# A change to a kernel

A Trainium2 kernel in raw Bass. Each change is traced through the code before it is run; then its result is given, and at the end why.

## The inputs

From the reference program:

~~~python
D_MODEL = 1024
BATCH = 1
SEQ = 512
DEPTH = 2
DEC_BATCH = 8
DEC_SEQ = 1
PAST_LEN = 4096
PAGE_SIZE = 128
GLA_HEADS = 4
GLA_DK = 48
GLA_DV = 96
GLA_LOWRANK = 16
GLA_TAU = 16.0
RET_HEADS = 4
RET_DK = 48
RET_DV = 96
ROPE_BASE = 10000.0
HGRN_HEADS = 4
HGRN_DK = 64
HGRN_DV = 64
MIX_WIDTH = GLA_HEADS * GLA_DV + RET_HEADS * RET_DV + HGRN_HEADS * HGRN_DV
IN_SIZES = (GLA_HEADS * GLA_DK, GLA_HEADS * GLA_DK, GLA_HEADS * GLA_DV, GLA_HEADS * GLA_DV, GLA_LOWRANK,
            RET_HEADS * RET_DK, RET_HEADS * RET_DK, RET_HEADS * RET_DV, RET_HEADS * RET_DV,
            HGRN_HEADS * HGRN_DK, HGRN_HEADS * HGRN_DK, HGRN_HEADS * HGRN_DV, HGRN_HEADS * HGRN_DV)
N_IN = sum(IN_SIZES)
CHUNK = 64
PEER_HEADS = 8
PEER_DQ = 256
N_KEYS = 128
N_EXPERTS = N_KEYS * N_KEYS
PEER_TOPK = 16
PEER_BLOCK = 128
PLE_DIM = 256
ALPHA = (2 * DEPTH) ** 0.25
BETA = (8 * DEPTH) ** -0.25
NORM_EPS = 1e-5
kernel_name = 'hymba_gla_retnet_hgrn2_peer_step'
~~~

The reference program's inputs, by name, type and shape:

~~~text
x_prompt: float32 [1, 512, 1024]
x_sample: float32 [8, 1, 1024]
p_prompt: float32 [2, 1, 512, 256]
p_sample: float32 [2, 8, 1, 256]
state_gla: float32 [2, 8, 4, 48, 96]
state_ret: float32 [2, 8, 4, 48, 96]
state_hgrn: float32 [2, 8, 4, 64, 64]
w_in: float32 [2, 1024, 3344]
gla_w_gate: float32 [2, 16, 192]
gla_b_gate: float32 [2, 192]
gla_norm: float32 [2, 4, 96]
ret_norm: float32 [2, 4, 96]
hgrn_lb_logits: float32 [2, 256]
hgrn_norm: float32 [2, 4, 64]
w_out: float32 [2, 1024, 1024]
ln1_g: float32 [2, 1024]
ln1_b: float32 [2, 1024]
ln2_g: float32 [2, 1024]
ln2_b: float32 [2, 1024]
peer_w_q: float32 [2, 1024, 2048]
peer_subkeys: float32 [2, 8, 2, 128, 128]
peer_u: float32 [2, 16384, 1024]
peer_v: float32 [2, 16384, 1024]
ple_proj: float32 [2, 256, 1024]
ple_gate: float32 [2, 1024, 1024]
~~~

## The kernel

This version passes the check below. Parts that the changes do not touch are left out, as marked.

~~~python
import concourse.bass as bass
from concourse import mybir
from contextlib import ExitStack
D, T, NP, NS = 1024, 520, 512, 8
KT = D // 128
HP, HT = 256, 264
CH = 16
NC = HP // CH
CT = 128 // CH
DEPTH = 2
ALPHA = (2 * DEPTH) ** 0.25
EPS = 1e-5
PH, TOPK, NKEY = 8, 16, 128
SLOTS = PH * TOPK
NEXP = NKEY * NKEY
STEPS4 = 4
WID = [128, 128, 128, 128, 8]
# ... lines 18 to 24 stand in the diff
VCOL = [0, 192, 768, 896, 384, 576]
SEQ = [4, 5, 0, 1, 2, 3]
STEPS = [[0, 1], [2, 3], [4, 5, 6, 7], [8, 9, 10, 11], [12, 13, 14, 15], []]
HEADS = {4: [4, 5], 5: [6, 7], 0: [0, 1], 1: [2, 3], 2: [8], 3: [9]}
ORDER = [s for f in SEQ for s in HEADS[f]]
# ... lines 30 to 37 left out
CONSTS = {}
_at = 0
for _n, _w in (("ident", 128), ("perm", 128), ("onesg", 96), ("onesh", 128), ("dmat", 512), ("cos", 520),
               ("sin", 520), ("chunkmask", HT), ("mask16", 8), ("causal", 256), ("rqdec", 256),
# ... lines 42 to 51 left out
ROWS = []
FIRST = {}
STEP_AT = []
for _s in range(STEPS4):
    STEP_AT.append(len(ROWS))
    for _l in range(2):
        FIRST[2 * _s + _l] = len(ROWS)
        ROWS += [("b", 2 * _s + _l, j) for j in range(SLOTS)]
        if _l == 0 and _s % 2:
            FIRST["s", _s // 2] = len(ROWS)
            ROWS += [("s", _s // 2, t) for t in range(NS)]
# ... lines 63 to 68 stand in the diff
         3: ("e3", 1, 1, [2, 4]), 4: ("e4", 1, 1, [3])}
BEFORE = [[], [0], [1], [2]]
MIXED = [1, 2, 3, None]
AFTER = [[], [], [], [3]]
# ... lines 73 to 94 left out
def gate_no(e, c, n):
    tiles = EMBED[e][3]
    return 4 * (X_NO[e, tiles[0]] - 1) + c * len(tiles) + tiles.index(n)
# ... lines 98 to 102 left out
def mixer_stages(s):
# ... lines 104 to 110 left out
    for i, f in enumerate(SEQ):
# ... lines 112 to 118 left out
        before = HEADS[SEQ[i - 1]] if i else []
        out += [(("c", s, h), 3.6 * w) for h in before + (HEADS[f] if i == 5 else [])]
# ... lines 121 to 138 left out
def _spread(stages, first, last):
    total = sum(w for _, w in stages)
# ... lines 141 to 144 left out
for _key, _ in mixer_stages(0):
# ... lines 146 to 150 left out
for _s in range(STEPS4):
# ... lines 152 to 154 left out
    _lead = LAG + 1 if BEFORE[_s] else 30
    _spread(_own, STEP_AT[_s] + _lead, STEP_AT[_s] + (196 if MIXED[_s] is not None else 70))
    for _e in AFTER[_s]:
        _spread(embedding_stages(_e), FIRST[2 * _s + 1] + LAG + 3, FIRST[2 * _s + 1] + 100)
SEARCH = {}
def _searches(g, ticks):
    for i in range(PH * 4):
        SEARCH.setdefault(ticks[i], []).append((g, i // 4, i % 4))
SEARCHED_FIRST = 2
for _i in range((PH - SEARCHED_FIRST) * 4):
    SEARCH.setdefault(6 + _i, []).append((0, SEARCHED_FIRST + _i // 4, _i % 4))
for _s in range(STEPS4):
    _a = STEP_AT[_s] + (30 if _s == 0 else 0)
    _searches(2 * _s + 1, [_a + i * (1 if _s == 0 else 2) for i in range(PH * 4)])
    if _s + 1 < STEPS4:
        _last = STEP_AT[_s + 1] - 4
        _ticks, _t = [], 0
        for _i in range(PH * 4):
            _from = TICK["s", _s + 1, _i // 8] + 2
            _t = max(_t + 1, _from)
            _ticks.append(max(_t, _last - (PH * 4 - _i) * 2))
        for _i in range(PH * 4 - 2, -1, -1):
# ... lines 177 to 179 left out
for _L in range(DEPTH):
    _a = STEP_AT[2 * _L + 1] + 66
# ... lines 182 to 184 left out
_order = [x for t in sorted(SEARCH) for x in SEARCH[t]]
assert all(x[-1] == 0 or y[:-1] + (y[-1] + 1,) == x for y, x in zip(_order, _order[1:]))
_blocks = [x for x in _order if x[0] != "s"]
assert _blocks == sorted(_blocks)
for _s in range(3):
    assert max(t for t in SEARCH if (2 * _s + 1, 7, 3) in SEARCH[t]) <= TICK["b", _s + 1, 0]
# ... lines 191 to 197 stand in the diff
    fp32, i32, u32 = mybir.dt.float32, mybir.dt.int32, mybir.dt.uint32
    ALU = mybir.AluOpType
    ACT = mybir.ActivationFunctionType
    AX = mybir.AxisListType
    ctx = ExitStack()
    with ctx:
        def sb(name, *shape, dt=fp32):
            return ctx.enter_context(nc.sbuf_tensor(name, list(shape), dt))
        X = sb("X", 128, 5, D)
        XT = sb("XT", 128, KT, HT)
        C = sb("C", 128, NCONST)
        WR = sb("WR", 128, SLOTW, WSLOT)
        SM = sb("SM", 128, NSMALL)
        LB = sb("LB", 128, 16)
        ST = sb("ST", 128, 5, 16)
# ... lines 213 to 219 stand in the diff
                n *= d
            v = R[:, at:at + n]
            if len(dims) == 1:
                return v
            names = "abcde"[:len(dims)]
            return v.rearrange(f"p ({' '.join(names)}) -> p {' '.join(names)}",
                               **{names[i]: dims[i] for i in range(1, len(dims))})
        Z = view(0, 16, HT)
        OT = view(4224, 10, HT)
        V = view(6864, 3, D)
        P = view(9936, 2, 4, NC, CH)
# ... lines 231 to 245 stand in the diff
        RS = sb("RS", 128, HT)
        DEC = sb("DEC", 128, 4, NC + NS)
# ... lines 248 to 255 stand in the diff
        BEST = sb("BEST", 128, TOPK)
        CI = sb("CI", 128, TOPK, dt=u32)
        CAB = sb("CAB", 128, 2, TOPK, dt=u32)
        ABF = sb("ABF", 128, 2, TOPK)
# ... lines 260 to 267 stand in the diff
        EFS = sb("EFS", 128, 2, TOPK)
        GQ = sb("GQ", 128, 2, TOPK)
        SQS = sb("SQS", 128, 2, 2)
        IDXS = sb("IDXS", 128, NS, dt=i32)
# ... lines 272 to 277 left out
        DB = [ctx.enter_context(nc.psum_tensor(f"D{i}", [128, 512], fp32)) for i in range(2)]
        SCP = ctx.enter_context(nc.psum_tensor("SCP", [128, 512], fp32))
        Y = ctx.enter_context(nc.psum_tensor("Y", [128, D], fp32))
        BANKS = {"A": A, "D": DB}
        SCSUM = SCP[SCROWS, 0:HP].rearrange("p (c j) -> p c j", j=CH)
        SCB = sb("SCB", 128, 2, CH, 2)
        sems = {n: ctx.enter_context(nc.semaphore(n)) for n in SIGNALS + DMASIGNALS}
# ... lines 285 to 288 left out
        v_fetched = [ctx.enter_context(nc.semaphore(f"v_fetched{i}")) for i in range(RV)]
        s_stored = [ctx.enter_context(nc.semaphore(f"s_stored{i}")) for i in range(2)]
        block = ctx.enter_context(nc.Block())
        def const(name, rows=128):
            at, n = CONSTS[name]
            return C[0:rows, at:at + n]
        ident = const("ident")
        iota16 = const("iota")
        JOB, COUNT = {}, {"A": 0, "D": 0}
# ... lines 298 to 338 left out
        def _(pe):
# ... lines 340 to 356 left out
            def turn(kind, s, n, at, rings):
                w = WID[n]
                for kg in range(2):
                    b = bank(rings[kg], kind, s, n, kg)
                    for k in range(4):
                        last = nc.tensor.transpose(b[:, k * w:(k + 1) * w],
                                                   X[0:w, n, (4 * kg + k) * 128:(4 * kg + k + 1) * 128],
                                                   ident[0:w, 0:w])
                    done(last, kind, s, n, kg)
            def mixer(s):
# ... lines 367 to 396 left out
                for i in range(4):
# ... lines 398 to 408 left out
                    for r in ROTATED[i]:
                        wait_emptied(pe, "z", s, FEATURES.index(("rq0", "rq1", "rk0", "rk1")[r]))
# ... lines 411 to 413 left out
                def score_step(step):
# ... lines 415 to 419 left out
                    at, _ = CONSTS["headsel"]
# ... lines 421 to 426 left out
                def mean_squares(hd):
                    rows = 96 if hd < 8 else 128
                    pe.wait_ge(sems["sq_ready"], 10 * s + ORDER.index(hd) + 1)
# ... lines 430 to 432 left out
                for i, f in enumerate(SEQ):
                    q, k = (8 + f, 4 + f) if f < 4 else (8 + f, 10 + f)
                    before = heads_before(i)
# ... lines 436 to 509 left out
                    if hf:
                        wait_emptied(pe, "dls", s, f, 1)
                        for h in range(2):
                            _, r0, rows = oplace(f, h)
# ... lines 514 to 536 left out
                    for h in range(2):
# ... lines 538 to 541 left out
                        _, r0, rows = oplace(f, h)
# ... lines 543 to 545 left out
                        for n in range(2):
                            chunks = [c for c in range(128 // step) if n or c or hf]
                            last = nc.tensor.matmul(b[r0:r0 + rows, n * 128:(n + 1) * 128], V[:, n, vcols(f, h)],
                                                    SCT[:, h, n, :], start=True, stop=not chunks)
                            for c in chunks:
                                g = n * (128 // step) + c
                                if g == 0:
                                    state = CAR[r, f, 0:rows]
                                else:
                                    state = S[r, g - 1, 0:rows] if f < 4 else SR[r, g - 1, 0:rows]
                                cols = slice(g * step, (g + 1) * step)
                                last = nc.tensor.matmul(b[r0:r0 + rows, cols], state, Z[r, q, cols],
# ... lines 558 to 566 left out
                for c in range(4):
                    yield "mix", s, c
                    wt = weights("wout", s, c).rearrange("p (s n) -> p s n", s=10)
                    for n, l in zip(tiles, range(3)):
                        b = bank("D", "mix", s, c, n)
                        for hd in EARLY + LATE:
# ... lines 573 to 576 left out
                            rows = 96 if hd < 8 else 128
                            last = nc.tensor.matmul(b[0:WID[n], 0:256], OT[0:rows, hd, l * 128:l * 128 + WID[n]],
                                                    wt[0:rows, hd, :], start=(hd == EARLY[0]), stop=(hd == LATE[-1]))
# ... lines 580 to 583 left out
                for l, n in enumerate(tiles):
# ... lines 585 to 587 left out
                for c in range(4):
# ... lines 589 to 607 left out
                    if hf:
                        b = bank("A", "s", s, c, 2)
                        for j in range(4):
                            r0 = 32 * ((2 * c + j // 2) % 4)
                            last = nc.tensor.matmul(b[r0:r0 + NS, (j % 2) * 128:(j % 2 + 1) * 128],
                                                    QT[:, (4 * c + j) % 8, HP:HT], sub[:, j, :],
# ... lines 614 to 616 left out
            def embedding(e):
# ... lines 618 to 624 left out
                for c in range(4):
                    for n in tiles:
                        yield "pg", e, c, n
                        l, w = TILES[EMBED[e][2]].index(n), WID[n]
# ... lines 629 to 640 left out
                        b = bank("D", "pp", e, c, n)
                        for k in range(2):
                            last = nc.tensor.matmul(b[0:w, 0:256], PT[:, k, l * 128:l * 128 + w], wp[:, k, :],
                                                    start=(k == 0), stop=(k == 1))
                        done(last, "pp", e, c, n)
# ... lines 646 to 658 stand in the diff
                    scaled, rows, end = WS8[:, j, :], NS, NS
                pe.wait_ge(v_fetched[v % RV], 16 * (v // RV + 1))
                for half in range(2):
                    c = slice(half * 512, (half + 1) * 512)
                    last = nc.tensor.matmul(Y[0:rows, c], scaled, GV[:, v % RV, c], start=(j == 0),
                                            stop=(j == end - 1))
                last.then_inc(sems["v_used"], 1)
# ... lines 666 to 668 left out
            for t in range(NTICK):
                if t < NROW and ROWS[t][0] == "s":
                    j = ROWS[t][2]
                    for half in range(2):
                        b = bank("D", "xb", ROWS[t][1], j, half)
                        done(nc.tensor.matmul(b[:, :], ident[0:NS, j:j + 1].to_broadcast([NS, 128]),
                                              X[0:NS, 4, half * 512:(half + 1) * 512],
                                              start=True, stop=True), "xb", ROWS[t][1], j, half)
                for L in range(DEPTH):
                    if t == SAMPLE_TURN[L]:
                        pe.wait_ge(sems["sample_known"], L + 1)
                        b = bank("D", "et", L)
                        for what, at in ((EFS, 0), (GQ, NS)):
                            for hq in range(4):
                                r = slice(32 * hq, 32 * hq + NS)
                                last = nc.tensor.matmul(b[32 * hq:32 * hq + 32, at:at + NS],
                                                        what[r, :, :].rearrange("p g k -> p (g k)"), ident[r, r],
                                                        start=True, stop=True)
                        done(last, "et", L)
                if t >= LAG:
                    accumulate(t - LAG)
# ... lines 690 to 693 left out
        def _(sp):
            sp.dma_start(C[:, :], consts).then_inc(sems["consts_loaded"], 16)
            sp.dma_start(X[:, 0:4, :], x_in[0:NP].rearrange("(n p) d -> p n d", p=128)) \
                .then_inc(sems["consts_loaded"], 16)
            sp.dma_start(X[0:NS, 4, :], x_in[NP:T]).then_inc(sems["consts_loaded"], 16)
# ... lines 699 to 705 left out
            def norm(L, which):
                for j in range(2):
                    sp.dma_start(LNP[:, j, :], lnp[L, 2 * which + j:2 * which + j + 1, :].to_broadcast([128, D])) \
# ... lines 709 to 754 left out
            def norm_of_embedding(e, after):
                _, L, hf, _ = EMBED[e]
                sp.wait_ge(sems["x1_ready"], X1_NO[after, TILES[after % 2][-1]])
                norm(L, 1)
                sp.dma_start(PT[:, :, 0:WIDTH[hf]], ptab[L, :, :, hf * HP:hf * HP + WIDTH[hf]]) \
                    .then_inc(sems["pt_loaded"], 16)
            def outputs(e):
                for n in EMBED[e][3]:
                    sp.wait_ge(sems["sg_used"], embedded(e, n))
                    w = WID[n]
                    sp.dma_start(y_out[n * 128:n * 128 + w], X[0:w, n, :]).then_inc(sems["y_stored"], 16)
# ... lines 766 to 776 left out
            sp.dma_start(PT[:, :, :], ptab[1, :, :, HP:T]).then_inc(sems["pt_loaded"], 16)
# ... lines 778 to 787 left out
        def _(pool):
            def mixer(s):
                hf = s % 2
                w = WIDTH[hf]
                def differences(step):
# ... lines 793 to 796 left out
                    b = Z[:, f, 0:HP].rearrange("p (c i) -> p c i", i=CH)
# ... lines 798 to 803 left out
                def squares(hd):
                    rows, t = 96 if hd < 8 else 128, ORDER.index(hd)
# ... lines 806 to 809 left out
                    nc.gpsimd.tensor_tensor(roots(hd)[0:rows, 0:w], OT[0:rows, hd, 0:w], OT[0:rows, hd, 0:w],
                                            ALU.mult).then_inc(sems["sq_ready"], 1)
                def gated(hd):
                    rows = 96 if hd < 8 else 128
                    pool.wait_ge(sems["on_scaled"], 10 * s + ORDER.index(hd) + 1)
                    wait_emptied(pool, "g", s, hd)
                    nc.gpsimd.tensor_tensor(OT[0:rows, hd, 0:w], OT[0:rows, hd, 0:w], Z[0:rows, ZGATE[hd], 0:w],
                                            ALU.mult).then_inc(sems["on_ready"], 1)
# ... lines 818 to 849 left out
                    squares(hd)
                for hd in HEADS[SEQ[-1]]:
                    gated(hd)
            def embedding(e):
# ... lines 854 to 860 stand in the diff
                kind, g, j = ROWS[i]
                if kind == "b" and j % TOPK == 0:
                    pool.wait_ge(sems["idx_ready"], PH * g + j // TOPK + 1)
                if kind == "s" and j == 0:
                    pool.wait_ge(sems["sample_idx"], g + 1)
# ... lines 866 to 874 stand in the diff
            work.run(-1)
# ... lines 876 to 884 stand in the diff
        def _(act):
            def emptied(ins, *name):
                ins.then_inc(free[JOB[name][0]], 1)
            def from_turn(kind, s, n, l, kg):
                w = WID[n]
                b = wait_full(act, kind, s, n, kg)
                emptied(nc.scalar.activation(XT[:, 4 * kg:4 * kg + 4, l * 128:l * 128 + w],
                                             b[:, 0:4 * w].rearrange("p (k t) -> p k t", k=4), ACT.Copy),
                        kind, s, n, kg)
            def rstd(no, n):
# ... lines 895 to 898 left out
                nc.scalar.activation(ST[0:w, n, 15:16], ST[0:w, n, 14:15], ACT.Exp, scale=-0.5) \
                    .then_inc(sems["rstd_ready"], 1)
            def mixer(s):
                L, hf = divmod(s, 2)
                w, tiles = WIDTH[hf], TILES[hf]
                for l, n in enumerate(tiles):
                    yield "xt", s, l
                    from_turn("xt", s, n, l, 0)
                for m, name in enumerate(FEATURES):
# ... lines 908 to 912 left out
                    if name == "glr":
                        emptied(nc.scalar.activation(T1[0:16, 0, 0:w], b[0:16, 0:w], ACT.Copy), "z", s, m)
                    else:
                        emptied(nc.scalar.activation(Z[:, ZSLOT[name], 0:w], b[:, 0:w], ACT.Copy,
                                                     scale=48 ** -0.5 if name[:2] == "gq" else 1.0), "z", s, m)
                def value(i, l):
                    wd = WID[tiles[l]]
                    b = wait_full(act, "v", s, i, l)
                    emptied(nc.scalar.activation(V[0:wd, l, i * 256:(i + 1) * 256], b[0:wd, 0:256], ACT.Copy),
                            "v", s, i, l)
                for i in range(4):
                    for l in range(len(tiles)):
                        yield "v", s, i, l
                        if l == 0 and i == 0:
                            act.drain()
                            nc.scalar.activation(Z[:, 6:8, 0:w], Z[:, 2:4, 0:w], ACT.Sigmoid, scale=-1.0)
                            nc.scalar.activation(Z[:, 10:12, 0:w], Z[:, 10:12, 0:w], ACT.Silu) \
                                .then_inc(sems["sigm_ready"], 1)
                        if l == 0 and i == 1:
                            act.wait_ge(sems["abs_ready"], s + 1)
                            nc.scalar.activation(T1[:, :, 0:w], T1[:, :, 0:w], ACT.Exp, scale=-1.0)
# ... lines 934 to 936 left out
                        if l == 0 and i == 2:
                            act.wait_ge(sems["hdiff_ready"], s + 1)
                            nc.scalar.activation(T1[:, 0:2, 0:w], T1[:, 0:2, 0:w], ACT.Exp, scale=-1.0)
# ... lines 940 to 942 left out
                        if l == 0 and i == 3:
                            act.wait_ge(sems["b_ready"], s + 1)
                            if hf:
                                nc.scalar.activation(DEC[:, :, NC:NC + NS], Z[:, 0:4, HP:HT], ACT.Exp)
                            nc.scalar.activation(DEC[:, :, 0:NC],
                                                 Z[:, 0:4, 0:HP].rearrange("p f (c i) -> p f c i", i=CH)[:, :, :, CH - 1],
# ... lines 949 to 955 left out
                def head_norms(heads):
                    for hd in heads:
                        rows, r = 96 if hd < 8 else 128, roots(hd)
                        b = wait_full(act, "ms", s, hd)
                        emptied(nc.scalar.activation(r[0:rows, 0:w], b[0:rows, 0:w], ACT.Ln,
                                                     bias=const("eps", rows)), "ms", s, hd)
                    act.drain()
                    for hd in heads:
                        rows, r = 96 if hd < 8 else 128, roots(hd)
                        nc.scalar.activation(r[0:rows, 0:w], r[0:rows, 0:w], ACT.Exp, scale=-0.5) \
                            .then_inc(sems["rms_ready"], 1)
                def output(kind, f, h):
                    c0, c1 = (HP, HT) if kind == "os" else (0, HP)
                    at, r0, rows = oplace(f, h)
                    b = wait_full(act, kind, s, f, h)
                    emptied(nc.scalar.activation(OT[r0:r0 + rows, at, c0:c1], b[r0:r0 + rows, 0:c1 - c0], ACT.Copy),
                            kind, s, f, h)
                yield "rot", s, 3
                pexp(0)
                if s:
                    act.wait_ge(sems["top_read"], PH * (2 * s - 1))
                for i, f in enumerate(SEQ):
# ... lines 978 to 981 left out
                    if f < 4:
                        act.wait_ge(sems["ek_ready"], 4 * s + f + 1)
                        nc.scalar.activation(SCT, SCT, ACT.Exp).then_inc(sems["eq_ready"], 1)
# ... lines 985 to 988 left out
                    if f < 4:
                        for n in range(2):
                            for half in range(2):
                                b = wait_full(act, "dl", s, f, n, half)
                                emptied(nc.scalar.activation(
                                    S[:, n * CT + 4 * half:n * CT + 4 * half + 4, 0:DV[f]],
                                    b[:, 0:384].rearrange("p (c v) -> p c v", c=4)[:, :, 0:DV[f]],
                                    ACT.Copy), "dl", s, f, n, half)
                    else:
                        b = wait_full(act, "rdl", s, f)
                        emptied(nc.scalar.activation(SR, b[:, 0:192].rearrange("p (c v) -> p c v", c=2),
                                                     ACT.Copy), "rdl", s, f)
# ... lines 1001 to 1005 left out
                    if 1 <= i < 5:
# ... lines 1007 to 1010 left out
                        elif s:
                            wait_full(act, "turn", s - 1, 3)
                        nc.scalar.activation(SCCOPY, SCP[SCROWS, 0:HP], ACT.Copy).then_inc(sems["sc_copied"], 1)
# ... lines 1014 to 1019 left out
                    for hd in gates_in(i):
                        yield "c", s, hd
                        rows = 96 if hd < 8 else 128
                        b = wait_full(act, "g", s, hd)
                        emptied(nc.scalar.activation(Z[0:rows, ZGATE[hd], 0:w], b[0:rows, 0:w], ACT.Silu),
# ... lines 1025 to 1034 left out
                for l, n in enumerate(tiles):
                    yield "ln1", s, l
                    rstd(LN_NO["m", s, n], n)
                for l, n in enumerate(tiles):
                    yield "x1t", s, l
                    from_turn("x1t", s, n, l, 0)
                for c in range(4):
                    for m in range(4 * c, 4 * c + 4):
                        yield "q", s, m
                        b = wait_full(act, "q", s, m)
                        emptied(nc.scalar.activation(QT[:, m % 8, 0:w], b[:, 0:w], ACT.Copy), "q", s, m)
                    yield "s", s, c
                    for l in range(2):
                        b = wait_full(act, "s", s, c, l)
                        emptied(nc.scalar.activation(SC[l][:, c * 512:(c + 1) * 512], b[:, :], ACT.Copy),
                                "s", s, c, l)
                    if hf:
                        b = wait_full(act, "s", s, c, 2)
                        for hh in range(2):
                            r = slice(32 * ((2 * c + hh) % 4), 32 * ((2 * c + hh) % 4) + NS)
                            last = nc.scalar.activation(SCS[r, c // 2, :], b[r, 0:256], ACT.Copy)
                        emptied(last, "s", s, c, 2)
            def embedding(e):
# ... lines 1058 to 1061 left out
                for n in tiles:
                    yield "x2t", e, n
                    for kg in range(2):
                        from_turn("x2t", e, n, TILES[EMBED[e][2]].index(n), kg)
                for c in range(4):
                    for n in tiles:
                        yield "pg", e, c, n
                        w = WID[n]
                        no = gate_no(e, c, n)
                        b = wait_full(act, "pg", e, c, n)
                        if no >= 2:
                            act.wait_ge(sems["sg_used"], no - 1)
                        emptied(nc.scalar.activation(SG[0:w, no % 2, :], b[0:w, 0:256], ACT.Sigmoid),
# ... lines 1075 to 1088 stand in the diff
                        if what[3] == 3:
                            L, grp = what[1:3]
                            act.wait_ge(sems["sample_found"], 2 * L + grp + 1)
                            nc.scalar.activation(GQ[:, grp, :], GQ[:, grp, :], ACT.Exp) \
                                .then_inc(sems["sample_gate"], 1)
                    elif what[2] == 3:
# ... lines 1095 to 1101 stand in the diff
                    kind, g, j = ROWS[t - 1]
                    if kind == "b" and j % TOPK == TOPK - 1:
                        act.wait_ge(sems["u_used"], t)
                        c = slice(j + 1 - TOPK, j + 1)
                        nc.scalar.activation(WGT[:, g % 2, c], SCORE[:, g % 2, c], ACT.Gelu) \
                            .then_inc(sems["gelu_ready"], 1)
                    if kind == "s" and j == NS - 1:
                        act.wait_ge(sems["u_used"], t)
# ... lines 1110 to 1115 left out
            for h in range(SEARCHED_FIRST):
                gate(0, h)
            for t in range(NTICK):
                exps(t)
# ... lines 1120 to 1125 stand in the diff
        @block.vector
        def _(dve):
            def emptied(ins, *name):
                ins.then_inc(free[JOB[name][0]], 1)
            def from_turn(kind, s, n, l):
                w = WID[n]
                b = wait_full(dve, kind, s, n, 1)
                emptied(nc.vector.tensor_copy(XT[:, 4:8, l * 128:l * 128 + w],
                                              b[:, 0:4 * w].rearrange("p (k t) -> p k t", k=4)), kind, s, n, 1)
            def statistics(n):
                w = WID[n]
                for j in range(2):
                    nc.vector.bn_stats(ST[0:w, n, 6 * j:6 * j + 6], X[0:w, n, j * 512:(j + 1) * 512])
# ... lines 1139 to 1141 left out
            def normalize(n, no, signal):
                w = WID[n]
                dve.wait_ge(sems["rstd_ready"], no)
                x = X[0:w, n, :]
                nc.vector.tensor_scalar(x, x, ST[0:w, n, 12:13], ST[0:w, n, 15:16], ALU.subtract, ALU.mult)
                dve.drain()
                nc.vector.tensor_tensor(x, x, LNP[0:w, 0, :], ALU.mult)
                dve.drain()
                nc.vector.tensor_tensor(x, x, LNP[0:w, 1, :], ALU.add).then_inc(sems[signal], 1)
            def mixer(s):
                L, hf = divmod(s, 2)
                w, tiles = WIDTH[hf], TILES[hf]
                if hf == 0:
# ... lines 1155 to 1160 left out
                    nc.vector.tensor_scalar(LB[:, 8:10], LB[:, 4:6], -1.0, 1.0, ALU.mult, ALU.add)
# ... lines 1162 to 1164 left out
                for l, n in enumerate(tiles):
# ... lines 1166 to 1168 left out
                for g in range(2):
                    b = wait_full(dve, "ga", s, g)
                    emptied(nc.vector.tensor_scalar(Z[:, g, 0:w], b[:, 0:w], SM[:, g:g + 1], None, ALU.add),
                            "ga", s, g)
                def rotate(r):
                    scale = 1.0 if r < 2 else 48 ** -0.5
                    c = slice(hf * HP, hf * HP + w)
                    z = Z[:, 12 + r, 0:w]
                    b = wait_full(dve, "rot", s, r)
                    emptied(nc.vector.scalar_tensor_tensor(out=ROT[:, 0:w], in0=b[:, 0:w], scalar=scale,
                                                           in1=const("sin")[:, c], op0=ALU.mult, op1=ALU.mult),
                            "rot", s, r)
                    nc.vector.scalar_tensor_tensor(out=z, in0=z, scalar=scale, in1=const("cos")[:, c],
                                                   op0=ALU.mult, op1=ALU.mult)
                    dve.drain()
                    nc.vector.tensor_tensor(z, z, ROT[:, 0:w], ALU.add)
# ... lines 1185 to 1188 left out
                nc.vector.scalar_tensor_tensor(out=T1[:, :, 0:w], in0=Z[:, 0:4, 0:w], scalar=-1.0,
                                               in1=Z[:, 0:4, 0:w], op0=ALU.mult, op1=ALU.max) \
                    .then_inc(sems["abs_ready"], 1)
                for h in range(2):
                    nc.vector.tensor_scalar(Z[:, 6 + h, 0:w], Z[:, 6 + h, 0:w], LB[:, 8 + h:9 + h], None, ALU.mult)
# ... lines 1194 to 1201 left out
                nc.vector.tensor_scalar(Z[:, 0:2, 0:w], Z[:, 0:2, 0:w], 1.0 / 16.0, None, ALU.mult)
                for h in range(2):
                    nc.vector.tensor_scalar(Z[:, 2 + h, 0:w], Z[:, 2 + h, 0:w], LB[:, 12 + h:13 + h], None, ALU.add)
# ... lines 1205 to 1208 left out
                nc.vector.scalar_tensor_tensor(out=T1[:, 0:2, 0:w], in0=T1[:, 0:2, 0:w], scalar=-1.0,
                                               in1=T1[:, 0:2, 0:w], op0=ALU.mult, op1=ALU.max) \
# ... lines 1211 to 1215 left out
                for h in range(2):
                    nc.vector.scalar_tensor_tensor(out=Z[:, 2 + h, 0:w], in0=Z[:, 2 + h, 0:w],
                                                   scalar=LB[:, 10 + h:11 + h], in1=T2[:, h, 0:w],
                                                   op0=ALU.max, op1=ALU.add)
# ... lines 1220 to 1293 left out
                def states(i, f):
# ... lines 1295 to 1302 left out
                    for c in range(0 if hf else 1, count):
                        end = FIN[:, i % 2, 0:v] if hf else CAR[:, f, 0:v]
# ... lines 1305 to 1312 left out
                def head_norm(hd):
                    rows = 96 if hd < 8 else 128
                    o = OT[0:rows, hd, 0:w]
                    dve.wait_ge(sems["rms_ready"], 10 * s + ORDER.index(hd) + 1)
# ... lines 1317 to 1322 left out
                for i, f in enumerate(SEQ):
# ... lines 1324 to 1356 left out
                    if f < 4:
                        dve.wait_ge(sems["eq_ready"], 4 * s + f + 1)
                        nc.vector.tensor_tensor(q, q, qx, ALU.mult)
                        nc.vector.tensor_tensor(k, k, kx, ALU.mult).then_inc(sems["kq_ready"], 1)
# ... lines 1361 to 1397 left out
                for c in range(4):
                    yield "mix", s, c
                    for n in tiles:
                        wd, cc = WID[n], slice(c * 256, (c + 1) * 256)
                        b = wait_full(dve, "mix", s, c, n)
                        emptied(nc.vector.scalar_tensor_tensor(out=X[0:wd, n, cc], in0=X[0:wd, n, cc], scalar=ALPHA,
                                                               in1=b[0:wd, 0:256], op0=ALU.mult, op1=ALU.add),
                                "mix", s, c, n)
                dve.drain()
                for l, n in enumerate(tiles):
                    yield "ln1", s, l
                    statistics(n)
                for l, n in enumerate(tiles):
# ... lines 1411 to 1415 left out
            def embedding(e):
# ... lines 1417 to 1426 left out
                for c in range(4):
                    for n in tiles:
# ... lines 1429 to 1434 left out
                        emptied(nc.vector.tensor_tensor(sg, sg, b[0:w, 0:256], ALU.mult), "pp", e, c, n)
                        dve.drain()
                        nc.vector.tensor_tensor(X[0:w, n, cc], X[0:w, n, cc], sg, ALU.add) \
# ... lines 1438 to 1450 left out
            def top(src, part, gates, place):
                if part < 2:
                    c = slice(part * 8, part * 8 + 8)
                    return best8([src[:, k * NKEY:(k + 1) * NKEY] for k in range(2)], [VV[:, k, c] for k in range(2)],
                                 [II[:, k, c] for k in range(2)], part == 0)
                if part == 2:
                    dve.drain()
                    nc.vector.tensor_copy(IF[:, :, :], II[:, :, :])
                    nc.vector.tensor_tensor(CAND[:, :, :], VV[:, 0, :].unsqueeze(2).to_broadcast([128, 16, 16]),
                                            VV[:, 1, :].unsqueeze(1).to_broadcast([128, 16, 16]), ALU.add)
                    cand = CAND[:, :, :].rearrange("p a b -> p (a b)")
                    for c in (slice(0, 8), slice(8, 16)):
                        last = best8([cand], [BEST[:, c]], [CI[:, c]], c.start == 0)
                    return last
                dve.drain()
                nc.vector.tensor_scalar(gates, BEST[:, :], BEST[:, 0:1], None, ALU.subtract)
                nc.vector.tensor_single_scalar(CAB[:, 0], CI[:, :], 4, ALU.logical_shift_right)
                nc.vector.tensor_single_scalar(CAB[:, 1], CI[:, :], 15, ALU.bitwise_and)
                dve.drain()
                nc.vector.tensor_copy(ABF[:, :, :], CAB[:, :, :])
                dve.drain()
                for k in range(2):
                    nc.vector.tensor_tensor(EQT[:, k], ABF[:, k].unsqueeze(2).to_broadcast([128, 16, 16]),
                                            iota16.unsqueeze(1).to_broadcast([128, 16, 16]), ALU.is_equal)
                dve.drain()
                for k in range(2):
                    nc.vector.tensor_tensor(EQT[:, k], EQT[:, k],
                                            IF[:, k, :].unsqueeze(1).to_broadcast([128, 16, 16]), ALU.mult)
                dve.drain()
                nc.vector.tensor_reduce(SEL[:, :, :], EQT[:, :, :, :], AX.X, ALU.add)
                dve.drain()
                nc.vector.scalar_tensor_tensor(out=EF[:, :], in0=SEL[:, 0], scalar=float(NKEY), in1=SEL[:, 1],
                                               op0=ALU.mult, op1=ALU.add)
                dve.drain()
                out, base = place
                return nc.vector.tensor_scalar(out, EF[:, :], float(base), None, ALU.add)
            def search(g, h, part):
# ... lines 1488 to 1495 stand in the diff
                    last.then_inc(sems["idx_ready"], 1)
            def search_samples(L, grp, part):
                if part == 0:
                    wait_emptied(dve, "s", 2 * L + 1, 2 * grp + 1, 2)
                last = top(SCS[:, grp, :], part, GQ[:, grp, :], (EFS[:, grp, :], L * NEXP))
                if part == 3:
                    last.then_inc(sems["sample_found"], 1)
            def sample_weights(L):
                dve.wait_ge(sems["sample_gate"], 2 * L + 2)
                nc.vector.tensor_reduce(SQS[:, 0, :], GQ[:, :, :], AX.X, ALU.add)
# ... lines 1506 to 1508 left out
                nc.vector.tensor_tensor(GQ[:, :, :], GQ[:, :, :], SQS[:, 1, :].unsqueeze(2).to_broadcast([128, 2, TOPK]),
                                        ALU.mult).then_inc(sems["sample_known"], 1)
            def sample_turned(L):
                b = wait_full(dve, "et", L)
                nc.vector.tensor_copy(IDXS[:, :], b[:, 0:NS]).then_inc(sems["sample_idx"], 1)
                emptied(nc.vector.tensor_copy(GATES[:, :], b[:, NS:2 * NS]), "et", L)
            def dot(t):
                kind, g, j = ROWS[t]
                u = GU[:, t % RU, :]
                dve.wait_ge(u_fetched[t % RU], 16 * (t // RU + 1))
                if kind == "b":
                    nc.vector.scalar_tensor_tensor(out=u, in0=u, scalar=1.0, in1=X[:, tile_of(g), :], op0=ALU.mult,
                                                   op1=ALU.mult, accum_out=SCORE[:, g % 2, j:j + 1]) \
                        .then_inc(sems["u_used"], 1)
                    return
                for half in range(2):
                    b = wait_full(dve, "xb", g, j, half)
                    uh = u[:, half * 512:(half + 1) * 512]
                    emptied(nc.vector.scalar_tensor_tensor(out=uh, in0=uh, scalar=1.0, in1=b[:, :], op0=ALU.mult,
                                                           op1=ALU.mult, accum_out=SSH[:, half, j:j + 1]),
                            "xb", g, j, half)
                dve.drain()
                nc.vector.tensor_tensor(SSC[:, j:j + 1], SSH[:, 0, j:j + 1], SSH[:, 1, j:j + 1], ALU.add) \
                    .then_inc(sems["u_used"], 1)
            def weigh(t):
                if not 3 <= t < NROW + 3:
                    return
# ... lines 1536 to 1542 stand in the diff
                    dve.drain()
                    nc.vector.reciprocal(SUM[:, 1:2], SUM[:, 0:1])
                    dve.drain()
                    dve.wait_ge(sems["gelu_ready"], no)
                    nc.vector.scalar_tensor_tensor(out=wgt, in0=gates, scalar=SUM[:, 1:2], in1=wgt, op0=ALU.mult,
                                                   op1=ALU.mult).then_inc(sems["w_ready"], 1)
                if kind == "s" and j == NS - 1:
                    dve.wait_ge(sems["sample_gelu"], g + 1)
                    nc.vector.tensor_tensor(WS[:, :], WS[:, :], GATES[:, :], ALU.mult)
                    dve.drain()
# ... lines 1553 to 1564 stand in the diff
            dve.wait_ge(sems["consts_loaded"], 64)
            nc.vector.tensor_tensor(LB[:, 4:6], LB[:, 0:2], LB[:, 2:4], ALU.max)
            dve.drain()
            nc.vector.tensor_tensor(LB[:, 0:2], LB[:, 0:2], LB[:, 4:6], ALU.subtract)
            nc.vector.tensor_tensor(LB[:, 2:4], LB[:, 2:4], LB[:, 4:6], ALU.subtract).then_inc(sems["small_init"], 1)
            dve.wait_ge(sems["small_init"], 2)
            nc.vector.tensor_tensor(LB[:, 4:6], LB[:, 0:2], LB[:, 2:4], ALU.add)
# ... lines 1572 to 1574 left out
            nc.vector.tensor_tensor(LB[:, 14:16], LB[:, 2:4], LB[:, 6:8], ALU.mult)
            nc.vector.memset(LB[:, 4:6], 0.0)
            nc.vector.memset(SCS[:, :, :], 0.0)
            nc.vector.memset(FIN[:, :, :], 0.0)
            work = Paced(beside(mixer, embedding))
            work.run(-1)
            for h in range(SEARCHED_FIRST):
# ... lines 1582 to 1587 stand in the diff
                    add_experts(t - LAG)
                for what in SEARCH.get(t, []):
                    if what[0] == "s":
                        search_samples(*what[1:])
# ... lines 1592 to 1602 left out
def kernel(x_prompt, x_sample, p_prompt, p_sample, state_gla, state_ret, state_hgrn,
# ... lines 1604 to 1609 left out
    cols = {n: np.zeros((128, w), f32) for n, (_, w) in CONSTS.items()}
    p = np.arange(128)
    cols["ident"][:] = np.eye(128)
# ... lines 1613 to 1615 left out
    cols["mask16"][:] = p[:, None] // CH == np.arange(CT)
# ... lines 1617 to 1621 left out
    cols["chunkmask"][:] = (t[:HT] < HP) & (t[:HT] % CH != 0)
# ... lines 1623 to 1633 left out
    for h in range(4):
        f, rows = h // 2, slice(64 * (h % 2), 64 * (h % 2) + 64)
        dist = i[None, :] - i[:, None]
        cols["dmat"][:, h * 128:(h + 1) * 128] = np.where(dist >= 0, np.exp(gamma[h] * np.maximum(dist, 0)), 0)
        cols["rqdec"][rows, f * 128:(f + 1) * 128] = np.exp(gamma[h] * (i + 1))
        cols["rkdec"][rows, f * 128:(f + 1) * 128] = np.exp(gamma[h] * (127 - i))
        cols["g128"][rows, f] = np.exp(gamma[h] * 128)
        cols["gam"][rows, f] = np.exp(gamma[h])
# ... lines 1642 to 1645 left out
    def pairs(at, width, f):
        out = np.zeros((DEPTH, D, 128), f32)
# ... lines 1648 to 1651 left out
    def wide(at, width, count):
        out = np.zeros((DEPTH, D, 128), f32)
# ... lines 1654 to 1660 left out
    feat = np.concatenate([tiles[n] for n in FEATURES] + [np.zeros((DEPTH, D, 128), f32)], axis=2)
# ... lines 1662 to 1683 left out
    wo = np.zeros((DEPTH, 128, 10, D), f32)
# ... lines 1685 to 1724 left out
~~~

## The check

Each version is built for the chip and then run in the instruction-level simulator with its race detector on. The run must end, and the outputs must be finite and agree with the reference within bounds. A version can fail by a data race, a semaphore race, a deadlock, NaN or inf, wrong values, a read of memory that it has not written, or a refusal by the build. The simulator fills memory that was never written with NaN and refuses most reads of bytes that still belong to an earlier tile.

## Change 1, to the kernel above

~~~diff
--- before.py
+++ after.py
@@ -18,7 +18,7 @@
 TILES = [[0, 1], [2, 3, 4]]
 WIDTH = [HP, HT]
 RU, RV = 5, 5
-NDIAG = 8
+NDIAG = 6
 LAG = 24
 AHEAD = 4
 DV = [96, 96, 64, 64, 96, 96]
@@ -63,6 +63,20 @@
 NROW = len(ROWS)
 STEP_AT.append(NROW)
 NTICK = NROW + LAG
+TAIL = NROW - LAG
+def by_vector(v):
+    kind, _, j = ROWS[v]
+    if kind == "s" or not 4 <= j < SLOTS - 1:
+        return False
+    return j % 4 == 2 if v < STEP_AT[3] else v >= TAIL and j % 2 == 0
+VEC = [by_vector(v) for v in range(NROW)]
+VEC_NO = [sum(VEC[:v + 1]) for v in range(NROW)]
+PE_NO = [v + 1 - VEC_NO[v] for v in range(NROW)]
+DIAGONALS = [v for v in range(NROW) if ROWS[v][0] == "b" and not VEC[v]]
+DIAG_NO = {v: k for k, v in enumerate(DIAGONALS)}
+SHARED = sorted({ROWS[v][1] for v in range(NROW) if VEC[v]})
+def groups_before(v):
+    return len({r[:2] for r in ROWS[:v]})
 def tile_of(g):
     return (g // 2 % 2) * 2 + g % 2
 EMBED = {0: ("e0", 0, 0, [0, 1]), 1: ("e1", 0, 1, [2, 3, 4]), 2: ("e2", 1, 0, [0, 1]),
@@ -191,7 +205,7 @@
 SIGNALS = """sigm_ready abs_ready log1p_ready hdiff_ready hlog_ready b_ready dec_ready eq_ready ek_ready kq_ready
 diff_ready min_ready pexp_ready p_ready p_used sc_copied sct_ready km_ready s_ready z_ready sq_ready
 rms_ready on_scaled on_ready mv_ready rstd_ready x1_ready x2_ready sg_used lb_ready small_init
-u_used v_used idx_ready top_read gate_ready gelu_ready w_ready diag_ready y_read
+u_used v_used v_added sum_begun idx_ready top_read gate_ready gelu_ready w_ready diag_ready y_read
 sample_found sample_gate sample_known sample_idx sample_gelu sample_w""".split()
 DMASIGNALS = "consts_loaded small_loaded lnp_loaded pt_loaded ss_loaded ss_stored y_stored".split()
 def build(nc, x_in, wstream, ptab, small, lnp, lblog, st_in, consts, utab, vtab, y_out, st_p, st_s):
@@ -213,7 +227,8 @@
         GU = sb("GU", 128, RU, D)
         GV = sb("GV", 128, RV, D)
         DIAG = sb("DIAG", 128, NDIAG, 128)
-        R = sb("R", 128, 17560)
+        YS = sb("YS", 128, D)
+        R = sb("R", 128, 17296)
         def view(at, *dims):
             n = 1
             for d in dims:
@@ -231,15 +246,15 @@
         S = view(11984, NC, 96)
         T1 = view(9936, 4, HT)
         T2 = view(10992, 4, HT)
-        ROT = view(13520, HT)
-        KM = view(13784, 2, CT, 128)
-        KMS = view(15832, NS, 128)
-        SCT = view(16856, 2, 2, 128)
-        SR = view(17368, 2, 96)
+        ROT = view(12100, HT)
+        KM = view(13520, 2, CT, 128)
+        KMS = view(15568, NS, 128)
+        SCT = view(16592, 2, 2, 128)
+        SR = view(17104, 2, 96)
         SCROWS = slice(64, 64 + 2 * CH)
-        SCCOPY = R[SCROWS, 15832:15832 + HP]
+        SCCOPY = R[SCROWS, 15568:15568 + HP]
         QT = view(0, 8, HT)
-        SC = [view(4224, 2 * PH * NKEY), view(13784, 2 * PH * NKEY)]
+        SC = [view(4224, 2 * PH * NKEY), view(13520, 2 * PH * NKEY)]
         LNP = view(6864, 2, D)
         PT = view(9936, 2, HT)
         SS = sb("SS", 128, NS, 96)
@@ -248,8 +263,8 @@
         CAR = sb("CAR", 128, 6, 96)
         FIN = sb("FIN", 128, 2, 96)
         SG = sb("SG", 128, 2, 256)
-        CAND = sb("CAND", 128, TOPK, TOPK)
         EQT = sb("EQT", 128, 2, TOPK, TOPK)
+        CAND = EQT[:, 0]
         VV = sb("VV", 128, 2, TOPK)
         II = sb("II", 128, 2, TOPK, dt=u32)
         IF = sb("IF", 128, 2, TOPK)
@@ -260,8 +275,8 @@
         SEL = sb("SEL", 128, 2, TOPK)
         EF = sb("EF", 128, TOPK)
         SUM = sb("SUM", 128, 2)
-        IDX = sb("IDX", 128, 4, SLOTS, dt=i32)
-        GATE = sb("GATE", 128, 4, SLOTS)
+        IDX = sb("IDX", 128, 3, SLOTS, dt=i32)
+        GATE = sb("GATE", 128, 3, SLOTS)
         SCORE = sb("SCORE", 128, 2, SLOTS)
         WGT = sb("WGT", 128, 2, SLOTS)
         SCS = sb("SCS", 128, 2, 2 * NKEY)
@@ -646,13 +661,13 @@
                     last_use(("pg", e, c), "pp", e, c, tiles[-1])
             def accumulate(v):
                 kind, g, j = ROWS[v]
-                if j == 0:
-                    before = len({r[:2] for r in ROWS[:v]})
-                    if before:
-                        pe.wait_ge(sems["y_read"], before)
+                if VEC[v]:
+                    return
+                if j == 0 and v:
+                    pe.wait_ge(sems["y_read"], groups_before(v))
                 if kind == "b":
-                    pe.wait_ge(sems["diag_ready"], v + 1 - sum(r[0] == "s" for r in ROWS[:v]))
-                    scaled, rows, end = DIAG[:, v % NDIAG, :], 128, SLOTS
+                    pe.wait_ge(sems["diag_ready"], DIAG_NO[v] + 1)
+                    scaled, rows, end = DIAG[:, DIAG_NO[v] % NDIAG, :], 128, SLOTS
                 else:
                     if j == 0:
                         pe.wait_ge(sems["sample_w"], g + 1)
@@ -854,7 +869,7 @@
                 yield from ()
             def fetch(ring, table, fetched, places, i):
                 kind, g, j = ROWS[i]
-                idx = IDX[:, g % 4, j:j + 1] if kind == "b" else IDXS[:, j:j + 1]
+                idx = IDX[:, g % 3, j:j + 1] if kind == "b" else IDXS[:, j:j + 1]
                 pool.indirect_dma_start(ring[:, i % places, :], None, table,
                                         bass.IndirectOffsetOnAxis(ap=idx, axis=0)).then_inc(fetched[i % places], 16)
             def fetch_u(i):
@@ -866,9 +881,13 @@
                 if i >= RU:
                     pool.wait_ge(sems["u_used"], i - RU + 1)
                 fetch(GU, utab, u_fetched, RU, i)
+            def late(i):
+                return i >= RV and VEC[i - RV]
             def fetch_v(i):
-                if i >= RV:
-                    pool.wait_ge(sems["v_used"], i - RV + 1)
+                if i >= RV and VEC[i - RV]:
+                    pool.wait_ge(sems["v_added"], VEC_NO[i - RV])
+                elif i >= RV:
+                    pool.wait_ge(sems["v_used"], PE_NO[i - RV])
                 fetch(GV, vtab, v_fetched, RV, i)
             pool.wait_ge(sems["consts_loaded"], 64)
             work = Paced(beside(mixer, embedding))
@@ -876,9 +895,11 @@
             for t in range(-max(RU, RV), NTICK):
                 if t >= 0:
                     work.run(t - 1)
+                if 0 <= t - 1 + RV - LAG < NROW and late(t - 1 + RV - LAG):
+                    fetch_v(t - 1 + RV - LAG)
                 if 0 <= t + RU < NROW:
                     fetch_u(t + RU)
-                if 0 <= t + RV - LAG < NROW:
+                if 0 <= t + RV - LAG < NROW and not late(t + RV - LAG):
                     fetch_v(t + RV - LAG)
             work.run()
         @block.scalar
@@ -1075,14 +1096,25 @@
                                 "pg", e, c, n)
             def diagonal(v):
                 kind, g, j = ROWS[v]
-                if kind == "s":
+                if v not in DIAG_NO:
                     return
                 if j % TOPK == 0:
                     act.wait_ge(sems["w_ready"], PH * g + j // TOPK + 1)
-                if v >= NDIAG:
-                    act.wait_ge(sems["v_used"], v - NDIAG + 1)
-                nc.scalar.activation(DIAG[:, v % NDIAG, :], ident, ACT.Copy, scale=WGT[:, g % 2, j:j + 1]) \
+                k = DIAG_NO[v]
+                if k >= NDIAG:
+                    act.wait_ge(sems["v_used"], PE_NO[DIAGONALS[k - NDIAG]])
+                nc.scalar.activation(DIAG[:, k % NDIAG, :], ident, ACT.Copy, scale=WGT[:, g % 2, j:j + 1]) \
                     .then_inc(sems["diag_ready"], 1)
+            def begin_sum(t):
+                if t < LAG + 1 or t - LAG - 1 >= NROW:
+                    return
+                v = t - LAG - 1
+                kind, g, j = ROWS[v]
+                if kind == "b" and j == 0 and g in SHARED:
+                    if v:
+                        act.wait_ge(sems["y_read"], groups_before(v))
+                    nc.scalar.activation(YS[:, :], X[:, tile_of(g), :], ACT.Copy, scale=ALPHA) \
+                        .then_inc(sems["sum_begun"], 1)
             def exps(t):
                 for what in SEARCH.get(t - 1, []):
                     if what[0] == "s":
@@ -1095,7 +1127,7 @@
                         gate(what[0], what[1])
             def gate(g, h):
                 act.wait_ge(sems["idx_ready"], PH * g + h + 1)
-                p = GATE[:, g % 4, h * TOPK:(h + 1) * TOPK]
+                p = GATE[:, g % 3, h * TOPK:(h + 1) * TOPK]
                 nc.scalar.activation(p, p, ACT.Exp).then_inc(sems["gate_ready"], 1)
             def gelus(t):
                 if 1 <= t <= NROW:
@@ -1120,6 +1152,7 @@
                 gelus(t)
                 if 0 <= t + AHEAD - LAG < NROW:
                     diagonal(t + AHEAD - LAG)
+                begin_sum(t)
                 work.run(t)
             work.run()
             Paced(embedding(4)).run()
@@ -1488,8 +1521,8 @@
                 if part == 0:
                     wait_emptied(dve, "s", g // 2, h // 2, g % 2)
                 c = slice(h * TOPK, (h + 1) * TOPK)
-                last = top(SC[g % 2][:, h * 2 * NKEY:(h + 1) * 2 * NKEY], part, GATE[:, g % 4, c],
-                           (IDX[:, g % 4, c], g // 4 * NEXP))
+                last = top(SC[g % 2][:, h * 2 * NKEY:(h + 1) * 2 * NKEY], part, GATE[:, g % 3, c],
+                           (IDX[:, g % 3, c], g // 4 * NEXP))
                 if part == 1:
                     last.then_inc(sems["top_read"], 1)
                 if part == 3:
@@ -1536,7 +1569,7 @@
                 kind, g, j = ROWS[t - 3]
                 if kind == "b" and j % TOPK == TOPK - 1:
                     c = slice(j + 1 - TOPK, j + 1)
-                    gates, wgt = GATE[:, g % 4, c], WGT[:, g % 2, c]
+                    gates, wgt = GATE[:, g % 3, c], WGT[:, g % 2, c]
                     no = PH * g + j // TOPK + 1
                     dve.wait_ge(sems["gate_ready"], no)
                     nc.vector.tensor_reduce(SUM[:, 0:1], gates, AX.X, ALU.add)
@@ -1553,12 +1586,23 @@
                     nc.vector.tensor_tensor(WS8[:, :, :], WS[:, :].unsqueeze(2).to_broadcast([128, NS, NS]),
                                             const("eye8").rearrange("p (a b) -> p a b", a=8), ALU.mult) \
                         .then_inc(sems["sample_w"], 1)
+            def add_row(v):
+                _, g, j = ROWS[v]
+                dve.wait_ge(sems["sum_begun"], SHARED.index(g) + 1)
+                dve.wait_ge(v_fetched[v % RV], 16 * (v // RV + 1))
+                dve.drain()
+                nc.vector.scalar_tensor_tensor(out=YS[:, :], in0=GV[:, v % RV, :], scalar=WGT[:, g % 2, j:j + 1],
+                                               in1=YS[:, :], op0=ALU.mult, op1=ALU.add).then_inc(sems["v_added"], 1)
             def add_experts(v):
                 kind, g, j = ROWS[v]
                 if j != (SLOTS if kind == "b" else NS) - 1:
                     return
                 x = X[:, tile_of(g), :] if kind == "b" else X[0:NS, 4, :]
-                dve.wait_ge(sems["v_used"], v + 1)
+                dve.wait_ge(sems["v_used"], PE_NO[v])
+                if kind == "b" and g in SHARED:
+                    dve.drain()
+                    nc.vector.tensor_tensor(x, YS[:, :], Y[:, :], ALU.add).then_inc(sems["y_read"], 1)
+                    return
                 nc.vector.scalar_tensor_tensor(out=x, in0=x, scalar=ALPHA,
                                                in1=Y[:, :] if kind == "b" else Y[0:NS, :], op0=ALU.mult, op1=ALU.add) \
                     .then_inc(sems["y_read"], 1)
@@ -1582,6 +1626,8 @@
                 for part in range(4):
                     search(0, h, part)
             for t in range(NTICK):
+                if t > LAG and VEC[t - LAG - 1]:
+                    add_row(t - LAG - 1)
                 if t < NROW:
                     dot(t)
                 if t >= LAG:
~~~

### Trace

**Step 1. The hunks.**
- `NDIAG` 8→6: the `DIAG` ring.
- `TAIL`, `by_vector`, `VEC`, `VEC_NO`, `PE_NO`, `DIAGONALS`, `DIAG_NO`, `SHARED`, `groups_before`: host tables.
- `SIGNALS`: adds `v_added` and `sum_begun`.
- SBUF: `YS` added, `R` cut to 17296, `ROT`, `KM`, `KMS`, `SCT`, `SR`, `SCCOPY`, `SC[1]` moved, `CAND` aliased to `EQT[:, 0]`, `IDX` and `GATE` cut to three slots.
- PE `accumulate`: skips VEC rows, counts by `DIAG_NO`.
- Pool: `fetch` uses `g % 3`; `fetch_v` waits on `v_added` or `v_used`, and some fetches come one tick late.
- ACT: `diagonal` skips VEC rows; new `begin_sum`; `gate` uses `g % 3`.
- DVE: `search` and `weigh` use `g % 3`; new `add_row`; `add_experts` gets a `YS` form.

**Step 2. Space and views.** Floats per partition: YS +1024, DIAG −256, R −264, CAND −256, IDX −128, GATE −128, a net −8. The total shrinks. In `R`: S spans 11984..13520, KM and SC[1] 13520..15568, KMS 15568..16592, SCT 16592..17104, SR 17104..17296. The end equals the size of `R`.

**Step 3. Does ROT at 12100..12364, inside S, collide?** T2 ends at 10992+1056 = 12048 and P at 11984, so only S is met. DVE writes and reads ROT in `rotate`. ACT writes S from the "dl" banks for f < 4, which SEQ places after f = 4 and 5, whose matmuls need the rotated q and k. The earlier reads of S by PE belong to the previous mixer, and DVE has waited for that mixer's "mix" banks. The place of `roots` is left out, so a clash there cannot be judged.

**Step 4. CAND over EQT[:, 0].** Part 2 opens with `dve.drain()` and writes CAND. Part 3 drains before writing EQT, and the `tensor_reduce` that last reads EQT is followed by a drain. The assert on `_order` keeps the four parts of one search consecutive. No clash. The slice is 16×16 contiguous, so the rearrange is legal.

**Step 5. Three slots of IDX and GATE.** Search g overwrites group g−3. For g = 2s+2 that is 2s−1, whose last row is STEP_AT[s]−1 and whose `add_experts` is at tick STEP_AT[s]+23. The search comes after the "s" stage of mixer s+1, which is spread from STEP_AT[s]+25 or later. For g = 2s+1 the old group ended 128 rows earlier. At `add_experts` DVE has seen `v_used` for the PE rows and `v_fetched` for its own, so the DMAs that read IDX are done. Ordered.

**Step 6. Which rows are VEC?** Below STEP_AT[3], j = 6, 10, ..., 126. In step 3 only `v >= TAIL`, that is NROW−24, which is group 7 with j ≥ 104: even j of 104, 106, ..., 126. SHARED = [0..5, 7]. j = 0 and j = 127 are never VEC, so PE keeps its `start` and `stop` matmuls.

**Step 7. Counters and the GV ring.** `v_used` rises once per non-VEC row, which is what PE_NO counts; `v_added` once per VEC row. Row i refills the slot of i−5, and `fetch_v` waits for that row's own consumer, which has waited for the full 16·n. A late row i goes out in pool trip i+20, ahead of row i+1 in the same trip, so the order is kept. Can it deadlock? Trip t waits for `add_row(t-25)`, the first act of DVE tick t, and trip t has already run `work.run(t - 1)`. DVE can therefore reach tick t. No cycle shows.

**Step 8. YS.** ACT writes it at tick v+25 of a group's j = 0 row, after `y_read` reaches `groups_before(v)`: 9 for group 7 (seven "b", two "s"). That covers the last read of YS. The read of X follows ACT's `u_used` wait in `gelus` at row 16, hence DVE's normalisation. DVE waits `SHARED.index(g) + 1` on `sum_begun`, 7 for group 7, before its first `add_row`, so the later overwrite of X is ordered too. Each `add_row` drains before reading YS and WGT; the Trainium skill states that two Vector instructions without a wait can read stale data, and the drain answers it. `add_experts` takes one PSUM input, Y, and one SBUF input, within the skill's limit of one PSUM tensor input. Row 126 is added in tick v+25, the same tick as `add_experts` of row 127 and ahead of it.

**Step 9. The DIAG ring.** ACT's diagonal k waits for `PE_NO[DIAGONALS[k - NDIAG]]`, the row that last used slot k%6. In group 6, with no VEC rows, ACT tick T waits for PE tick T−2, which needs only earlier ACT ticks. Sound.

**Step 10. Who tells ACT that WGT is final?** The only printed wait on it is in `diagonal`: `if j % TOPK == 0: act.wait_ge(sems["w_ready"], PH * g + j // TOPK + 1)`. It now stands after `if v not in DIAG_NO: return`. Is any row with j%16 = 0 VEC? Below STEP_AT[3], j%4 = 2, never. In the tail the test is `j % 2 == 0`: j = 112 is row NROW−16 ≥ TAIL, so VEC[NROW−16] is true. `diagonal` returns there before the wait for 8·7+7+1 = 64. Row 113 is a diagonal, but 113%16 = 1, so it waits for nothing on `w_ready`. Neither do 115, 117, ..., 127. The last value of `w_ready` that ACT waits for is 63, at j = 96.

**Step 11. Does another wait give the order?** DVE writes WGT[:, 1, 112:128] in `weigh` at tick NROW+2, in place over ACT's Gelu, after `gelu_ready`. ACT reads column 113 at tick NROW+5. Its waits by then:
- `u_used` at NROW in `gelus`, which is DVE's dot of tick NROW−1, earlier than the weigh.
- `v_used` for the diagonal six back. Before 113 come 111, 109, 107, 105, 103, 102, so row 102. PE's row 102 needs its diagonal and its fetch, and that fetch waited on row 97, a PE row. No DVE link.
- Diagonals 115, 117 and 119 wait for 103, 105, 107; their fetches waited on rows 98, 100, 102, all PE rows.
- Diagonal 121 waits for row 109, whose fetch waited on `add_row` of 104 at DVE tick NROW+1, still before the weigh.
- Diagonal 123 waits for row 111, whose fetch waited on 106, added at tick NROW+3. Only here does an order appear.

No search remains in the last step, `begin_sum` ran at FIRST[7]+25, and the embedding stages end by FIRST[7]+100. Of the left-out lines 1110 to 1115, the first sits in the sample branch of `gelus`, which group 7 does not enter, and the others stand ahead of ACT's tick loop. So ACT's reads of columns 113 to 121 are unordered with DVE's write of the same bytes. The ticks are program positions only; the engines run independently and synchronise through semaphores alone, as the Trainium skill says.

**Step 12. Weighing.** Space, rings, counters and YS hold. The lost `w_ready` wait in the last chunk of group 7 leaves a read and a write of WGT with nothing between them on every schedule. If ACT does run ahead, the diagonals would carry ungated Gelu values and the numbers would be wrong as well, but the missing order itself is what the race detector should report first. Forecast: a data race on WGT.

Verdict before the run: it fails with a data race (chance of passing: 4 in 100).

### Result

The version failed with a data race.

~~~text
RaceCondition: Single-core race (core 0)
READ(WGT) without proper synchronization with prior op WRITE(WGT) which is Activation instruction #1666, but this READ is only synchronized with Activation instructions through #1662.
Prior Instruction I-22311 : ACT Activation wait:S[u_used]>=1040 out=[dt.float32@WGT_set+240:[[256, 128], [1, 16]]] in=[dt.float32@SCORE_set+240:[[256, 128], [1, 16]], 0, 1, 0] func=ActivationFunctionType.Gelu  update:S[gelu_ready]++1
Current Instruction I-22317 : ACT Activation wait:S[v_used]>=829 out=[dt.float32@DIAG_set+256:[[768, 128], [1, 128]]] in=[dt.float32@C_set:[[3219, 128], [1, 128]], 0, dt.float32@WGT_set+241:[[256, 128], [1, 1]], 0] func=ActivationFunctionType.Copy  update:S[diag_ready]++1
~~~

## Trying a fix

Step 10 found this lost `w_ready` wait. The prior WRITE, I-22311 (`u_used` 1040), is the Gelu on WGT columns 112 to 127; the READ, I-22317 (`v_used` 829), takes column 113. The message pairs ACT with ACT, while step 11 paired ACT's read with DVE's write.

~~~diff
--- before.py
+++ after.py
@@ -1097,8 +1097,8 @@
             def diagonal(v):
                 kind, g, j = ROWS[v]
+                if kind == "b" and j % TOPK == 0:
+                    act.wait_ge(sems["w_ready"], PH * g + j // TOPK + 1)
                 if v not in DIAG_NO:
                     return
-                if j % TOPK == 0:
-                    act.wait_ge(sems["w_ready"], PH * g + j // TOPK + 1)
                 k = DIAG_NO[v]
                 if k >= NDIAG:
~~~

At row 112 of group 7, ACT now waits for `w_ready` 64, which follows the Gelu through `gelu_ready` and DVE's weighing, so both writes precede the reads. DVE signals it at tick NROW+2 and ACT waits at NROW+4, as before the change, so no cycle should form. No count or space changes. The stop came near the end, leaving only the last rows and output for a hidden fault. Chance of passing: 90 in 100.

The patched version passed the check.

The run bears out that the hoisted wait, which ACT now meets at row 112, restores the order for the diagonals of rows 113 to 127 that ACT builds; the patched version was not run on a chip. The patch cures the fault: the wait stands where it stood before the change, and the VEC rows and rings stay. No other place needs mending. The forecast's "leaving only the last rows and output for a hidden fault" is too narrow: ACT still had `Paced(embedding(4)).run()` ahead.

## Why change 1 failed

The deciding rule is the code's: the chunk's first diagonal carries the wait for all sixteen. Before the change `diagonal` returned only for "s" rows, so row 112 always waited. The change makes row 112 of group 7 a VEC row, and `diagonal` returns for it before the wait. DVE raises `w_ready` to 64 only after it has waited for `gelu_ready`, so the lost wait had also put ACT's reads behind ACT's own Gelu, which is the pair in the message.

On a chip (not run) nothing would hold ACT's read behind DVE's in-place gating of the same columns, and the skill pages say that engines synchronise only through semaphores; ungated weights are possible.

The trace in hindsight. The forecast of a data race on WGT was right. Steps 10 and 11 decided it.

Step 11 followed only the DVE write. The reported write is ACT's own Gelu, a second hazard from the same lost wait that the trace did not name. Its "No search remains in the last step" is also false as written: group 7's own search runs in that step, at ticks STEP_AT[3] to STEP_AT[3]+62, and a sample search is placed from STEP_AT[3]+66. Group 7's search is over some 200 ticks before ACT reads column 113, and the sample search must end before the sample rows that precede group 7 can be fetched, so neither gives the missing order and the conclusion stands.

Step 5: "ended 128 rows earlier" is 136 for g = 5, whose old group 2 is followed by eight sample rows; the ordering still holds.

Steps 3 and 11 rest partly on left-out lines. The patched version settles, for the simulator, the moved views, the three-slot rings and YS, which it keeps.

To carry over. When a change lets some rows skip a routine, check whether a wait placed on the first row of a chunk serves the later rows too, and test the skip rule against every such first row, the last chunk included.
